# A change to a kernel

A Trainium2 kernel in raw Bass. Each change is traced through the code before it is run; then its result is given, and at the end why.

## The inputs

From the reference program:

~~~python
D_MODEL = 1024
BATCH = 1
SEQ = 512
DEPTH = 1
CHUNK = 64
ROPE_THETA = 10000.0
EPS = 1e-6
RET_HEADS = 4
RET_DK = 64
RET_DV = 128
SWA_Q_HEADS = 8
SWA_KV_HEADS = 2
SWA_HD = 64
SWA_WINDOW = 128
SWA_WINDOW_CHUNKS = SWA_WINDOW // CHUNK
HG_HEADS = 4
HG_DK = 128
HG_DV = 128
HG_BLOCK = 16
MEM_LEN = 256
MEM_HEADS = 4
MEM_HD = 128
D_FF = 2816
CONV_W = 3
N_BRANCH = 3
BRANCH_W = 512
IN_SIZES = (RET_HEADS * RET_DK, RET_HEADS * RET_DK, RET_HEADS * RET_DV, RET_HEADS * RET_DV,
            SWA_Q_HEADS * SWA_HD, SWA_KV_HEADS * SWA_HD, SWA_KV_HEADS * SWA_HD,
            HG_HEADS * HG_DK, HG_HEADS * HG_DK, HG_HEADS * HG_DV, HG_HEADS * HG_DV,
            N_BRANCH * D_MODEL)
IN_COLS = sum(IN_SIZES)
kernel_name = "hybrid_ret_swa_hgrn2_block"
_drawn_inputs = setup_inputs
def setup_inputs(seed: int = 0) -> dict:
    key = jax.random.key(seed)
    ks = jax.random.split(key, 24)
    f32 = jnp.float32
    def w(k, shape, fan_in):
        return jax.random.normal(k, shape, f32) * (fan_in ** -0.5)
    def gain(k, shape):
        return 1.0 + 0.02 * jax.random.normal(k, shape, f32)
    positions = (jnp.arange(SEQ, dtype=jnp.int32)[None, :]
                 + CHUNK * jax.random.randint(ks[2], (BATCH, 1), 0, 64, dtype=jnp.int32))
    return {
        "x": jax.random.normal(ks[0], (BATCH, SEQ, D_MODEL), f32),
        "mem": jax.random.normal(ks[1], (BATCH, MEM_LEN, D_MODEL), f32),
        "positions": positions,
        "norm_mix_g": gain(ks[3], (DEPTH, D_MODEL)),
        "w_in": w(ks[4], (DEPTH, D_MODEL, IN_COLS), D_MODEL),
        "swa_sinks": 0.5 * jax.random.normal(ks[5], (DEPTH, SWA_Q_HEADS), f32),
        "hg_lb_logits": jax.random.normal(ks[6], (DEPTH, HG_HEADS * HG_DK), f32),
        "hg_norm_g": gain(ks[7], (DEPTH, HG_HEADS * HG_DV)),
        "w_branch": w(ks[8], (DEPTH, N_BRANCH, BRANCH_W, D_MODEL), BRANCH_W),
        "w_out": w(ks[9], (DEPTH, D_MODEL, D_MODEL), D_MODEL),
        "norm_mem_g": gain(ks[10], (DEPTH, D_MODEL)),
        "mem_norm_g": gain(ks[11], (DEPTH, D_MODEL)),
        "w_mq": w(ks[12], (DEPTH, D_MODEL, MEM_HEADS * MEM_HD), D_MODEL),
        "w_mkv": w(ks[13], (DEPTH, D_MODEL, 2 * MEM_HEADS * MEM_HD), D_MODEL),
        "w_mo": w(ks[14], (DEPTH, MEM_HEADS * MEM_HD, D_MODEL), MEM_HEADS * MEM_HD),
        "norm_ffn_g": gain(ks[15], (DEPTH, D_MODEL)),
        "w_up": w(ks[16], (DEPTH, D_MODEL, 2 * D_FF), D_MODEL),
        "conv_w": w(ks[17], (DEPTH, CONV_W, 2 * D_FF), CONV_W),
        "conv_b": 0.01 * jax.random.normal(ks[18], (DEPTH, 2 * D_FF), f32),
        "w_down": w(ks[19], (DEPTH, D_FF, D_MODEL), D_FF),
        "final_norm_g": gain(ks[20], (D_MODEL,)),
    }
def setup_inputs(seed=0):
    import zlib
    import numpy as np
    out = dict(_drawn_inputs(seed))
    spreads = {}
    factors = {'norm_mix_g': 3.476,
     'swa_sinks': 64.0,
     'hg_norm_g': 8.0,
     'norm_mem_g': 8.0,
     'mem_norm_g': 8.0,
     'norm_ffn_g': 13.243,
     'conv_b': 26.127,
     'final_norm_g': 8.663}
    for name, (base, spread) in spreads.items():
        noise = np.random.default_rng([zlib.crc32(name.encode()), seed]).standard_normal(out[name].shape)
        drawn = base * np.exp(spread * noise) if base else spread * noise
        out[name] = __import__('jax').numpy.asarray(drawn.astype(out[name].dtype))
    for name, factor in factors.items():
        out[name] = (out[name] * factor).astype(out[name].dtype)
    return out
~~~

## The kernel

This version passes the check below. Parts that the changes do not touch are left out, as marked.

~~~python
from contextlib import ExitStack
import numpy as np
import concourse.bass as bass
from concourse import mybir
ALU = mybir.AluOpType
ACT = mybir.ActivationFunctionType
F32 = mybir.dt.float32
F32R = mybir.dt.float32r
I32 = mybir.dt.int32
U32 = mybir.dt.uint32
AX_X = mybir.AxisListType.X
P = 128
D = 1024
S = 512
KD = D // P
NT = S // P
EPS = 1e-6
L = 64
BR = 512
KB = BR // P
FF = 2816
KF = FF // P
M = 256
MT = M // P
H = 4
# ... lines 26 to 30 left out
PAIRS = [C_HF, C_HF + 256, C_HQ, C_HQ + 256, C_HI, C_HI + 256, C_HO, C_HO + 256,
         C_RQ, C_RK, C_RV, C_RV + 256, C_RG, C_RG + 256, C_SQ, C_SQ + 256, C_SK]
N_G0 = len(PAIRS)
N_G1 = N_G0 + KD
N_LINE = N_G1 + 2
# ... lines 36 to 43 stand in the diff
KH = KF // 2
K_ID = 0
# ... lines 46 to 49 left out
R_CONV = 0
R_GAIN = 4 * 2 * KF
R_HG = R_GAIN + 5 * KD
R_ALL = R_HG + 2 * H
G_MIX, G_MEM, G_MEMN, G_FFN, G_FIN = (R_GAIN + KD * i for i in range(5))
# ... lines 55 to 58 left out
        scale = 2.0 ** (11 - int(np.floor(np.log2(abs(rest)))))
# ... lines 60 to 63 left out
class Slot:
    def __init__(self, c, i=None, per=0):
        self.c, self.i, self.per = c, i, per
        self.s = c % 2
    def __add__(self, k):
        return Slot(self.c + k, self.i, self.per)
    def n(self, k=0):
        return self.c + k if self.i is None else self.i * self.per + (self.c + k)
    def loads(self):
        c = 32 * (self.c // 2 + 1)
        return c if self.i is None else self.i * (16 * self.per) + c
# ... lines 75 to 77 left out
    def sig(self, ins, sem=None):
        sem = self.own if sem is None else sem
        ins.then_inc(sem, 1)
        self.last = sem
        self.count[sem.name] = self.count.get(sem.name, 0) + 1
    def settle(self):
        n = self.count[self.last.name]
        per = self.per.get(self.last.name, 0)
        self.eng.wait_ge(self.last, n if self.i is None or not per else self.i * per + n)
    def enter(self, i, per):
        self.i, self.per, self.base = i, {s.name: k for s, k in per}, dict(self.count)
    def leave(self, turns):
        for name, n in self.count.items():
            k = n - self.base.get(name, 0)
            assert k == self.per.get(name, 0), (name, k)
            self.count[name] = n + k * (turns - 1)
        self.i, self.per = None, {}
def hybrid_layer(nc, x, mem, positions, norm_mix_g, w_in, swa_sinks, hg_lb_logits, hg_norm_g, w_branch,
# ... lines 96 to 98 left out
    with ctx:
        KIB = 1024
# ... lines 101 to 108 left out
        hH = fixed("hH", [P, KD, S], F32R)
        hL = fixed("hL", [P, KD, S], F32R)
# ... lines 111 to 113 left out
        ident = fixed("ident", [P, P])
        ones = fixed("ones", [P, 8])
        par = fixed("par", [P, R_ALL])
        rstd_row = fixed("rstd_row", [P, S])
        rstd = fixed("rstd", [P, 2 * NT])
# ... lines 119 to 122 left out
        U = [U0, U0 + 8 * KIB] + [A + 8 * KIB * i for i in range(6)]
        U_AT = A + 48 * KIB
        U_R = U_AT + 20 * KIB
        U_C = U_R + 16 * KIB
# ... lines 127 to 151 left out
        xtok = at("xtok", U_R, [P, NT, D])
        junk = at("junk", U[0], [P, D])
        rows_conv = at("rows_conv", U[2], [2 * KF, 4, P])
        rows_gain = at("rows_gain", U[2] + 2 * KIB, [KD, 5, P])
        rows_hg = at("rows_hg", U[2] + 5 * KIB, [H, 2, P])
# ... lines 157 to 189 left out
        sP = [at("sP0", U[7], [P, 16, P]), at("sP1", U_AT, [P, 16, P])]
# ... lines 191 to 200 left out
        sqr = at("sqr", U_C + 8 * KIB, [P, S])
        ssqT = at("ssqT", U[4] + 4 * KIB, [P, S])
        memtok = at("memtok", U[4], [P, MT, D])
        mjunk = at("mjunk", U_AT + 8 * KIB, [P, D])
        memH = at("memH", U_C + 10 * KIB, [P, KD, M], F32R)
        memL = at("memL", U[6], [P, KD, M], F32R)
        mkT = at("mkT", U_AT + 16 * KIB, [P, H, M])
        mV = at("mV", U[4], [P, MT, BR])
        mq = at("mq", U[5], [P, H, S])
        mP = [at(f"mP{i}", U[7] + 4 * KIB * i, [P, NT, M]) for i in range(2)]
        mPT = [at(f"mPT{i}", U[2] + 4 * KIB * i, [P, MT, S]) for i in range(2)]
        moH = at("moH", U[3], [P, H, S], F32R)
        moL = at("moL", U_AT, [P, H, S], F32R)
        actH = at("actH", A, [P, KF, S], F32R)
        actL = at("actL", A + 44 * KIB, [P, KF, S], F32R)
        B = A + 88 * KIB
        za = at("za", B, [P, S + 2])
        zu = at("zu", B + 2080, [P, S + 2])
        ca = at("ca", B + 4160, [P, S])
        cu = at("cu", B + 4160 + 2 * KIB, [P, S])
        prod = at("prod", B + 4160 + 4 * KIB, [P, S])
        fsq = at("fsq", B + 4160 + 6 * KIB, [P, S])
        xg = at("xg", B + 4160 + 8 * KIB, [P, S])
        ssqF = at("ssqF", B + 4160 + 10 * KIB, [P, S])
        assert B + 4160 + 12 * KIB <= nc.sbuf_usable_end
        otok = at("otok", H_AT, [P, NT, D])
        ps = ctx.enter_context(nc.psum_tensor("ps", [P, 8, S], F32))
# ... lines 228 to 235 stand in the diff
         lb_exp, ang_ready, sin_ready, wide_ready, tab_out, tab_ready) = sems(
             "set_up att_zero par_T par_ready std_ready rstd_ready xT_out h_hi h_ready row_out lb_arg "
             "lb_exp ang_ready sin_ready wide_ready tab_out tab_ready")
        (hg_sig, hg_arg, hg_ln, hg_G, hg_eG, hg_e16, hg_qs, hg_qin, hg_enG, hg_diff, hg_ed, hg_kq, hg_og,
         lev_out, lev_kq, lev_taken, hg_o, hg_sq, hg_ms, hg_std, hg_rs, hg_row, hg_yf, hg_hi, yc_ready) = sems(
# ... lines 241 to 246 left out
        g_in, g_sig, mix_sum, mix_hi, mix_ready = sems("g_in g_sig mix_sum mix_hi mix_ready")
        m_std, m_rs, m_norm, m_T, m_hi, m_ready = sems("m_std m_rs m_norm m_T m_hi m_ready")
        x_new, x_hi, x_sq, x_lo, x_acc, n_ms, n_std, n_rs, n_row, n_ready = sems(
            "x_new x_hi x_sq x_lo x_acc n_ms n_std n_rs n_row n_ready")
        a_sc, a_max, a_exp, a_prob, a_T, a_PT, a_o, a_hi, a_ready = sems(
            "a_sc a_max a_exp a_prob a_T a_PT a_o a_hi a_ready")
        f_conv, f_silu, f_prod, f_hi, f_ready = sems("f_conv f_silu f_prod f_hi f_ready")
        o_new, o_sq, o_g, o_acc, o_T, o_tok, o_ms, o_std, o_rs, o_fin = sems(
            "o_new o_sq o_g o_acc o_T o_tok o_ms o_std o_rs o_fin")
        block = ctx.enter_context(nc.Block())
        @block.sync
        def _(sp):
# ... lines 259 to 268 left out
            def load_pair(n, w, c0):
                v = raw[n.s][:, :].rearrange("p (k c) -> p k c", k=KD)
                load(n, *((v[:, k:k + 4, :], w[:, k:k + 4, bass.ds(c0, 256)]) for k in (0, 4)))
# ... lines 272 to 281 left out
            def load_down(n, j, half):
                v = raw[n.s][:, 0:KH * P].rearrange("p (k c) -> p k c", k=KH)
# ... lines 284 to 292 stand in the diff
            sp.dma_start(rows_gain[:, 3, :], norm_ffn_g[0].rearrange("(k p) -> k p", p=P)).then_inc(par_in, 16)
            sp.dma_start(rows_gain[:, 4, :], final_norm_g.rearrange("(k p) -> k p", p=P)).then_inc(par_in, 16)
            sp.dma_start(rows_hg[:, 0, :], hg_norm_g[0].rearrange("(k p) -> k p", p=P)).then_inc(par_in, 16)
            sp.dma_start(rows_hg[:, 1, :], hg_lb_logits[0].rearrange("(k p) -> k p", p=P)).then_inc(par_in, 16)
            sp.dma_start(rows_conv[:, 0:3, :],
                         conv_w[0].rearrange("j (k p) -> k j p", p=P)).then_inc(par_in, 16)
# ... lines 299 to 325 left out
            with sp.Fori(0, KD // 2) as i:
                for k in range(2):
                    load_gate(Slot(N_G2 + k, i, 2), 1, i * 2 + k)
# ... lines 329 to 337 stand in the diff
                for k in range(2):
                    load_mo(Slot(N_MO + k, i, 2), i * 512 + 256 * k)
            with sp.Fori(0, KF // 2) as i:
# ... lines 341 to 346 left out
            for t in range(NT):
                sp.wait_ge(o_fin, t + 1)
                sp.dma_start(osrc[:, t, :], otok[:, t, :]).then_inc(out_done, 16)
            sp.wait_ge(out_done, 16 * NT)
        @block.gpsimd
# ... lines 352 to 363 stand in the diff
            def enter(n, banks=True):
                pe.wait_ge(lo_ready, n.n(1))
                if banks and n.c >= 2:
                    pe.wait_ge(taken, n.n(-1))
# ... lines 368 to 383 stand in the diff
                vh, vl = weights(n, None, KD, 256)
                for t in range(tiles):
                    b = 2 * n.s + (t // 2 if tiles == NT else t)
                    c0 = 256 * (t % 2) if tiles == NT else 0
                    f = slice(P * t, P * t + P)
# ... lines 389 to 395 stand in the diff
                last.then_inc(done, 1)
            def rows_of(cols, bank, done):
                for t in range(NT):
                    last = pe.matmul(ps[:, bank, P * t:P * t + P], cols[:, t:t + 1].to_broadcast([P, P]), ident[:, :],
                                     start=True, stop=True)
                last.then_inc(done, 1)
            def column_sums(groups, bank, done):
                for c, tiles in enumerate(groups):
                    for m, a in enumerate(tiles):
# ... lines 405 to 423 stand in the diff
                    for h in range(H):
                        f = slice(P * i, P * i + P)
                        last = pe.matmul(ps[:, 4 + i, P * h:P * h + P], ks[:, h, f], hgQ[:, h, f],
                                         start=True, stop=True)
                    last.then_inc(lev_out, 1)
# ... lines 429 to 455 left out
            def s_values(hf):
# ... lines 457 to 464 left out
                last.then_inc(s_o, 1)
            def job(n):
                if n == 0:
                    pe.wait_ge(rstd_ready, 1)
# ... lines 469 to 475 stand in the diff
                    pe.wait_ge(tab_ready, 2)
                    for i in range(NT):
                        for h in range(H):
                            f = slice(P * i, P * i + P)
                            last = pe.matmul(ps[:, 4 + i, P * h:P * h + P], hgK[:, h, f], hgQ[:, h, f],
# ... lines 481 to 549 left out
                elif n in (22, 24):
                    hf = (n - 22) // 2
                    pe.wait_ge(s_arg, 2)
                    pe.wait_ge(s_prob, hf + 1)
# ... lines 554 to 560 stand in the diff
                    pe.wait_ge(s_PT, 4 * hf + 4)
                    s_values(hf)
                elif n == 26:
# ... lines 564 to 570 stand in the diff
                n = Slot(c)
# ... lines 572 to 578 stand in the diff
                    tile_product(n, 0, KD, 256, 0, KD, hH, hL, first_done)
# ... lines 580 to 599 left out
            with pe.Fori(0, KD // 2) as i:
# ... lines 601 to 607 stand in the diff
                vh, vl = weights(n, None, KD, 256)
                for e in range(2):
# ... lines 610 to 630 stand in the diff
                for t in range(NT):
                    last = pe.matmul(ps[:, 4 + t // 2, 256 * (t % 2):256 * (t % 2) + 256], mq[:, h, P * t:P * t + P],
                                     mkT[:, h, :], start=True, stop=True)
                last.then_inc(a_sc, 1)
            def a_transposes(h):
                pe.wait_ge(a_prob, h + 1)
# ... lines 637 to 682 stand in the diff
            with pe.Fori(0, KF // 2 - 1) as i:
                for k in range(2):
                    up(Slot(N_UP + 2 + k, i, 2))
            def down_half(n, q, half):
                enter(n, banks=False)
                vh, vl = weights(n, None, KH, P)
                product(ps[:, 4 + q, :],
                        [(vh[:, k, :], vl[:, k, :], actH[:, KH * half + k, :], actL[:, KH * half + k, :])
                         for k in range(KH)], slot_done, start=half == 0, stop=half == 1)
            def back(m, q):
# ... lines 693 to 699 stand in the diff
                    pe.wait_ge(o_new, m.n(-1))
# ... lines 701 to 717 left out
        def _(act):
            q = Order(act, act_step)
            def do(out_ap, in_ap, fn, sem=None, **kw):
                q.sig(act.activation(out_ap, in_ap, fn, **kw), sem)
            def hi(n, width=2048):
                act.wait_ge(raw_in[n.s], n.loads())
# ... lines 724 to 742 stand in the diff
            do(trig[:, 0], ang[:, :, :], ACT.Sin, sin_ready, scale=0.5)
# ... lines 744 to 748 left out
            def job(n):
# ... lines 750 to 824 left out
                if n == 25:
# ... lines 826 to 833 left out
                    for t in range(MT):
                        do(memtok[:, t, :], memtok[:, t, :], ACT.Copy, m_norm if t else None,
                           scale=memst[:, 4 + t:5 + t])
            def gate_sigmoid(n):
# ... lines 838 to 844 stand in the diff
            for b in range(4):
                act.wait_ge(m_T, b + 1)
                for e in range(2):
                    do(memH[:, 2 * b + e, :], ps[:, 4 + b, 256 * e:256 * e + 256], ACT.Copy, m_hi,
                       scale=par[:, G_MEMN + 2 * b + e:G_MEMN + 2 * b + e + 1])
# ... lines 850 to 881 left out
            for c in range(4):
                n = Slot(N_OUT + c)
# ... lines 884 to 896 stand in the diff
                if h >= 2:
                    act.wait_ge(a_T, 2 * h - 2)
                for t in range(NT):
                    do(mP[h % 2][:, t, :], ps[:, 4 + t // 2, 256 * (t % 2):256 * (t % 2) + 256], ACT.Exp,
                       a_exp if t == NT - 1 else None, scale=scale, bias=mstat[:, 1, h, t:t + 1],
                       accum_out=mstat[:, 2, h, t:t + 1])
            def a_transposed(h):
                for m in range(MT):
                    act.wait_ge(a_T, 2 * h + m + 1)
                    if h >= 2:
                        act.wait_ge(a_o, h - 1)
# ... lines 908 to 953 stand in the diff
                if m.c:
                    act.wait_ge(o_acc, m.n())
                do(fsq[:, :], xT[:, bass.ds(m.n(), 1), :], ACT.Square, o_sq)
            def to_frames(m, qq):
                act.wait_ge(o_T, m.n(1))
                do(otok[:, :, bass.ds(m.n() * P, P)], ps[:, 6 + qq, :].rearrange("p (t d) -> p t d", t=NT), ACT.Copy,
# ... lines 960 to 970 stand in the diff
            down_tile(Slot(1), 1)
# ... lines 972 to 983 left out
        def _(dve):
            q = Order(dve, dve_step)
            def tt(out_ap, a, b, op, sem=None):
                q.sig(dve.tensor_tensor(out_ap, a, b, op), sem)
# ... lines 988 to 990 left out
            def stt(out_ap, a, s, b, op0, op1, sem=None):
                q.sig(dve.scalar_tensor_tensor(out_ap, a, s, b, op0, op1), sem)
            def copy(out_ap, a, sem=None):
                q.sig(dve.tensor_copy(out_ap, a), sem)
            def lo(n, width=2048):
                dve.wait_ge(hi_ready, n.n(1))
                tt(wL[n.s][:, 0:width], raw[n.s][:, 0:width], wH[n.s][:, 0:width].bitcast(F32), ALU.subtract, lo_ready)
            q.sig(dve.memset(ones[:, :], 1.0))
            q.sig(dve.memset(restart[:, :], 1.0))
            q.settle()
# ... lines 1001 to 1017 stand in the diff
            for t in range(NT):
# ... lines 1019 to 1042 left out
            def read_T(n, dst0, dst1):
                for e, (dst, ready, sem) in enumerate(((dst0, first_done, None), (dst1, slot_done, taken))):
                    dve.wait_ge(ready, n.n(1))
                    tt(dst, ps[:, 2 * n.s + e, :], rstd_row[:, :], ALU.mult, sem)
# ... lines 1047 to 1250 left out
            def gate_out(n, dst, sem=taken):
                dve.wait_ge(slot_done, n.n(1))
                dve.wait_ge(g_sig, n.n(1 - N_G0))
                tt(dst, gate[n.s][:, :], ps[:, 2 * n.s + 1, :], ALU.mult, sem)
            pairs = {0: (hgF, 0), 1: (hgF, 2), 2: (hgQ, 0), 3: (hgQ, 2), 6: (hgO, 0), 7: (hgO, 2), 8: (rqk, 0),
# ... lines 1256 to 1262 stand in the diff
                    read_T(n, t[:, e, :], t[:, e + 1, :])
                elif c in (4, 5):
# ... lines 1265 to 1319 left out
            def new_x(n, c, e, gain):
# ... lines 1321 to 1328 left out
                g = e.n(gain if gain == G_MEM else gain - KD)
# ... lines 1330 to 1348 stand in the diff
                for e in range(2):
                    new_x(n, e, Slot(2 * c + e), G_MEM)
            def read_keys(n, h):
                for e in range(2):
                    dve.wait_ge((first_done, slot_done)[e], n.n(1))
                    copy(mkT[:, h + e, :], ps[:, 2 * n.s + e, 0:M], taken if e else None)
# ... lines 1355 to 1358 left out
            def a_maximum(h):
                dve.wait_ge(a_sc, h + 1)
                q.sig(dve.reduce_max(mstat[:, 0, h, :], ps[:, 4:6, :].rearrange("p b (t m) -> p (b t) m", t=2), AX_X))
                q.settle()
                ts(mstat[:, 1, h, :], mstat[:, 0, h, :], -float(P) ** -0.5, None, ALU.mult, sem=a_max)
            def a_normed(h):
                dve.wait_ge(a_exp, h + 1)
                q.sig(dve.reciprocal(mstat[:, 3, h, :], mstat[:, 2, h, :]))
                q.settle()
                tt(mP[h % 2][:, :, :], mP[h % 2][:, :, :], mstat[:, 3, h, :].unsqueeze(2).to_broadcast([P, NT, M]),
# ... lines 1369 to 1416 stand in the diff
                q.settle()
# ... lines 1418 to 1425 stand in the diff
                tt(prod[:, :], ca[:, :], cu[:, :], ALU.mult, f_prod)
            def ffn_lower(n):
                dve.wait_ge(f_hi, n.n(1 - N_UP))
                j = bass.ds(n.n(-N_UP), 1)
                tt(actL[:, j, :], prod[:, :], actH[:, j, :].bitcast(F32), ALU.subtract, f_ready)
# ... lines 1431 to 1456 stand in the diff
                tt(t, t, ps[:, 4 + qq, :], ALU.add, o_new)
                if m.c:
                    dve.wait_ge(o_T, m.n())
                q.settle()
                ts(xg[:, :], t, par[:, bass.ds(m.n(G_FIN), 1)], None, ALU.mult, sem=o_g)
# ... lines 1462 to 1512 left out
~~~

## The check

Each version is built for the chip and then run in the instruction-level simulator with its race detector on. The run must end, and the outputs must be finite and agree with the reference within bounds. A version can fail by a data race, a semaphore race, a deadlock, NaN or inf, wrong values, a read of memory that it has not written, or a refusal by the build. The simulator fills memory that was never written with NaN and refuses most reads of bytes that still belong to an earlier tile.

## Change 1, to the kernel above

~~~diff
--- before.py
+++ after.py
@@ -36,8 +36,8 @@
 N_G2 = N_G1 + KD
 N_OUT = N_G2 + KD
 N_MK = N_OUT + 4
-N_MQ = N_MK + 2
-N_MV = N_MQ + 2
+N_MQ = N_MK + 1
+N_MV = N_MK + 4
 N_MO = N_MV + 2
 N_UP = N_MO + 4
 N_DN = N_UP + KF
@@ -228,8 +228,9 @@
         def sems(names):
             return [ctx.enter_context(nc.semaphore(name)) for name in names.split()]
         raw_in = sems("raw_in0 raw_in1")
-        ident_in, const_in, x_in, par_in, mem_in, x2_in, out_done = sems(
-            "ident_in const_in x_in par_in mem_in x2_in out_done")
+        x_in = sems("x_in0 x_in1 x_in2 x_in3")
+        ident_in, const_in, par_in, mem_in, x2_in, out_done = sems(
+            "ident_in const_in par_in mem_in x2_in out_done")
         hi_ready, lo_ready, first_done, slot_done, taken = sems("hi_ready lo_ready first_done slot_done taken")
         dve_step, act_step, pool_step = sems("dve_step act_step pool_step")
         (set_up, att_zero, par_T, par_ready, std_ready, rstd_ready, xT_out, h_hi, h_ready, row_out, lb_arg,
@@ -284,9 +285,10 @@
                 load(n, *((v[:, a:b, :], wdn[:, KH * half + a:KH * half + b, bass.ds(j * P, P)])
                           for a, b in ((0, 6), (6, KH))))
             xsrc = x[0].rearrange("(t p) d -> p t d", p=P)
+            sp.dma_start(xtok[:, 0, :], xsrc[:, 0, :]).then_inc(x_in[0], 16)
             sp.dma_start(ident[:, :], consts[:, K_ID:K_ID + P]).then_inc(ident_in, 16)
-            for t in range(NT):
-                sp.dma_start(xtok[:, t, :], xsrc[:, t, :]).then_inc(x_in, 16)
+            for t in range(1, NT):
+                sp.dma_start(xtok[:, t, :], xsrc[:, t, :]).then_inc(x_in[t], 16)
             sp.dma_start(rows_gain[:, 0, :], norm_mix_g[0].rearrange("(k p) -> k p", p=P)).then_inc(par_in, 16)
             sp.dma_start(rows_gain[:, 1, :], norm_mem_g[0].rearrange("(k p) -> k p", p=P)).then_inc(par_in, 16)
             sp.dma_start(rows_gain[:, 2, :], mem_norm_g[0].rearrange("(k p) -> k p", p=P)).then_inc(par_in, 16)
@@ -329,9 +331,8 @@
             for c in range(4):
                 load_pair(Slot(N_OUT + c), wout, 256 * c)
             for c in range(2):
-                load_pair(Slot(N_MK + c), wmkv, 256 * c)
-            for c in range(2):
-                load_pair(Slot(N_MQ + c), wmq, 256 * c)
+                load_pair(Slot(N_MK + 2 * c), wmkv, 256 * c)
+                load_pair(Slot(N_MQ + 2 * c), wmq, 256 * c)
             for c in range(2):
                 load_pair(Slot(N_MV + c), wmkv, BR + 256 * c)
             with sp.Fori(0, 2) as i:
@@ -352,12 +353,25 @@
         def _(pool):
             for i in range(NT):
                 pool.memset(att[i][:, :, :], 0.0).then_inc(att_zero, 1)
+            pool.wait_ge(m_T, 4)
+            for k in range(2 * KD):
+                pool.wait_ge(x_sq, k + 1)
+                if k % KD == 0:
+                    if k:
+                        pool.wait_ge(n_ms, 1)
+                    pool.tensor_copy(ssqT[:, :], sqr[:, :]).then_inc(x_acc, 1)
+                else:
+                    pool.wait_ge(x_acc, k)
+                    pool.tensor_tensor(ssqT[:, :], ssqT[:, :], sqr[:, :], ALU.add).then_inc(x_acc, 1)
         @block.tensor
         def _(pe):
-            def product(out_ap, terms, done=None, start=True, stop=True):
-                passes = [(a, b) for lh, ll, rh, rl in terms for a, b in ((lh, rh), (lh, rl), (ll, rh))]
-                for m, (a, b) in enumerate(passes):
-                    last = pe.matmul(out_ap, a, b, start=start and m == 0, stop=stop and m == len(passes) - 1)
+            def product(out_ap, terms, done=None, start=True, stop=True, ready=None, first=1):
+                for k, (lh, ll, rh, rl) in enumerate(terms):
+                    if ready is not None:
+                        pe.wait_ge(ready, first + k)
+                    for m, (a, b) in enumerate(((lh, rh), (lh, rl), (ll, rh))):
+                        last = pe.matmul(out_ap, a, b, start=start and k + m == 0,
+                                         stop=stop and m == 2 and k == len(terms) - 1)
                 if done is not None:
                     last.then_inc(done, 1)
                 return last
@@ -368,16 +382,16 @@
             def weights(n, k, kt, cols):
                 return (wH[n.s][:, 0:kt * cols].rearrange("p (k c) -> p k c", k=kt),
                         wL[n.s][:, 0:kt * cols].rearrange("p (k c) -> p k c", k=kt))
-            def tile_product(n, c, kt, cols, k0, k1, xh, xl, done, xk0=0, width=S):
+            def tile_product(n, c, kt, cols, k0, k1, xh, xl, done, xk0=0, width=S, ready=None, first=1):
                 vh, vl = weights(n, None, kt, cols)
                 b = 2 * n.s + c
                 cc = P * c if cols > P else 0
                 product(ps[:, b, 0:width],
                         [(vh[:, k, cc:cc + P], vl[:, k, cc:cc + P], xh[:, k - xk0, 0:width], xl[:, k - xk0, 0:width])
-                         for k in range(k0, k1)], done)
-            def pair_T(n, xh, xl, kt=KD, width=S):
+                         for k in range(k0, k1)], done, ready=ready, first=first)
+            def pair_T(n, xh, xl, kt=KD, width=S, ready=None, first=1):
                 enter(n)
-                tile_product(n, 0, kt, 256, 0, kt, xh, xl, first_done, 0, width)
+                tile_product(n, 0, kt, 256, 0, kt, xh, xl, first_done, 0, width, ready, first)
                 tile_product(n, 1, kt, 256, 0, kt, xh, xl, slot_done, 0, width)
             def pair_V(n, xh, xl, tiles=NT):
                 enter(n)
@@ -389,7 +403,7 @@
                     done = {tiles // 2 - 1: first_done, tiles - 1: slot_done}.get(t)
                     product(ps[:, b, c0:c0 + 256],
                             [(xh[:, k, f], xl[:, k, f], vh[:, k, :], vl[:, k, :]) for k in range(KD)], done)
-            def transposes(bank, blocks, done):
+            def transposes(blocks, done):
                 for out_ap, in_ap in blocks:
                     k = in_ap.shape[0]
                     last = pe.transpose(out_ap, in_ap, ident[0:k, 0:k])
@@ -405,19 +419,26 @@
                         last = pe.matmul(ps[:, bank, c:c + 1], a, ones[:, 0:1], start=m == 0,
                                          stop=m == len(tiles) - 1)
                 last.then_inc(done, 1)
+            def x_tile(t, k):
+                return pe.transpose(ps[:, k, P * t:P * t + P], xtok[:, t, P * k:P * k + P], ident[:, :])
             pe.wait_ge(ident_in, 16)
-            pe.wait_ge(par_in, 9 * 16)
-            blocks = [(ps[:, 0, R_CONV + 2 * KF * i:R_CONV + 2 * KF * (i + 1)], rows_conv[:, i, :]) for i in range(4)]
-            blocks += [(ps[:, 0, R_GAIN + KD * i:R_GAIN + KD * (i + 1)], rows_gain[:, i, :]) for i in range(5)]
-            blocks += [(ps[:, 0, R_HG + H * i:R_HG + H * (i + 1)], rows_hg[:, i, :]) for i in range(2)]
-            transposes(0, blocks, par_T)
-            pe.wait_ge(x_in, 16 * NT)
-            for k in range(KD):
-                b = (k + 1) % 8
-                if b == 0:
-                    pe.wait_ge(par_ready, 1)
-                transposes(b, [(ps[:, b, P * t:P * t + P], xtok[:, t, P * k:P * k + P]) for t in range(NT)], xT_out)
-            pe.wait_ge(h_ready, KD)
+            for t in range(NT):
+                pe.wait_ge(x_in[t], 16)
+                for k in range(KD - 1):
+                    last = x_tile(t, k)
+                    if t == NT - 1:
+                        last.then_inc(xT_out, 1)
+                if t == 0:
+                    pe.wait_ge(par_in, 9 * 16)
+                    blocks = [(ps[:, KD - 1, R_CONV + 2 * KF * i:R_CONV + 2 * KF * (i + 1)], rows_conv[:, i, :])
+                              for i in range(4)]
+                    blocks += [(ps[:, KD - 1, R_GAIN + KD * i:R_GAIN + KD * (i + 1)], rows_gain[:, i, :]) for i in range(5)]
+                    blocks += [(ps[:, KD - 1, R_HG + H * i:R_HG + H * (i + 1)], rows_hg[:, i, :]) for i in range(2)]
+                    transposes(blocks, par_T)
+            pe.wait_ge(par_ready, 1)
+            for t in range(NT):
+                last = x_tile(t, KD - 1)
+            last.then_inc(xT_out, 1)
             def levels(li, ks, banks_free):
                 for i in range(NT):
                     pe.wait_ge(lev_taken, banks_free + i + 1)
@@ -469,7 +490,7 @@
                     rows_of(rstd, 4, row_out)
                     pe.wait_ge(wide_ready, 1)
                     for i in range(2):
-                        transposes(5 + i, [(ps[:, 5 + i, P * t:P * t + P],
+                        transposes([(ps[:, 5 + i, P * t:P * t + P],
                                             wide[:, i, t].rearrange("p q f -> p (q f)")) for t in range(NT)], tab_out)
                 elif n == 5:
                     pe.wait_ge(hg_kq, 2)
@@ -554,7 +575,7 @@
                     if hf:
                         pe.wait_ge(yb_ready, 1)
                     for b in range(4):
-                        transposes(4 + b, [(ps[:, 4 + b, P * (u % 4):P * (u % 4) + P], sP[hf][:, u, :])
+                        transposes([(ps[:, 4 + b, P * (u % 4):P * (u % 4) + P], sP[hf][:, u, :])
                                            for u in range(4 * b, 4 * b + 4)], s_T)
                 elif n in (23, 25):
                     hf = (n - 23) // 2
@@ -564,7 +585,7 @@
                     pe.wait_ge(m_norm, 1)
                     pe.wait_ge(yb_ready, 2)
                     for b in range(4):
-                        transposes(4 + b, [(ps[:, 4 + b, 256 * e + P * t:256 * e + P * t + P],
+                        transposes([(ps[:, 4 + b, 256 * e + P * t:256 * e + P * t + P],
                                             memtok[:, t, P * (2 * b + e):P * (2 * b + e) + P])
                                            for e in range(2) for t in range(MT)], m_T)
             for c in range(N_G0):
@@ -572,7 +593,7 @@
                 if c in (4, 5, 10, 11):
                     pair_V(n, hH, hL)
                 elif c < N_G0 - 1:
-                    pair_T(n, hH, hL)
+                    pair_T(n, hH, hL, ready=None if c else h_ready)
                 else:
                     enter(n)
                     vh, vl = weights(n, None, KD, 256)
@@ -601,7 +622,6 @@
                 for k in range(2):
                     gate_and_branch(Slot(N_G2 + k, i, 2), ybH, ybL)
             pe.wait_ge(x2_in, 16)
-            pe.wait_ge(mix_ready, KD)
             for c in range(4):
                 n = Slot(N_OUT + c)
                 enter(n)
@@ -610,21 +630,11 @@
                     o = ps[:, 2 * n.s + e, :]
                     d0 = P * (2 * c + e)
                     product(o, [(vh[:, k, P * e:P * e + P], vl[:, k, P * e:P * e + P], mixH[:, k, :], mixL[:, k, :])
-                                for k in range(KD)], stop=False)
+                                for k in range(KD)], stop=False, ready=None if c or e else mix_ready)
                     for t in range(NT):
                         last = pe.matmul(o[:, P * t:P * t + P], xtok2[:, t, d0:d0 + P], ident[:, :], start=False,
                                          stop=t == NT - 1)
                     last.then_inc((first_done, slot_done)[e], 1)
-            pe.wait_ge(m_ready, KD // 2)
-            pair_T(Slot(N_MK), memH, memL, width=M)
-            pe.wait_ge(x_acc, KD)
-            column_sums([[ssqT[:, P * t:P * t + P]] for t in range(NT)], 4, n_ms)
-            pair_T(Slot(N_MK + 1), memH, memL, width=M)
-            pe.wait_ge(n_rs, 1)
-            rows_of(rstd, 5, n_row)
-            pe.wait_ge(x_lo, KD)
-            pair_T(Slot(N_MQ), hH, hL)
-            pair_T(Slot(N_MQ + 1), hH, hL)
             def a_scores(h):
                 if h:
                     pe.wait_ge(a_exp, h)
@@ -637,46 +647,72 @@
                 if h:
                     pe.wait_ge(a_PT, 2 * h)
                 for m in range(MT):
-                    transposes(6 + m, [(ps[:, 6 + m, P * t:P * t + P], mP[h % 2][:, t, P * m:P * m + P])
+                    transposes([(ps[:, 6 + m, P * t:P * t + P], mP[h % 2][:, t, P * m:P * m + P])
                                        for t in range(NT)], a_T)
             def a_values(h):
                 pe.wait_ge(a_PT, 2 * h + 2)
                 for m in range(MT):
-                    last = pe.matmul(ps[:, h, :], mV[:, m, P * h:P * h + P], mPT[h % 2][:, m, :], start=m == 0,
+                    last = pe.matmul(ps[:, h ^ 2, :], mV[:, m, P * h:P * h + P], mPT[h % 2][:, m, :], start=m == 0,
                                      stop=m == MT - 1)
                 last.then_inc(a_o, 1)
-            pe.wait_ge(taken, N_MV)
+            pe.wait_ge(m_ready, KD // 2)
+            pair_T(Slot(N_MK), memH, memL, width=M)
+            pe.wait_ge(x_acc, KD)
+            column_sums([[ssqT[:, P * t:P * t + P]] for t in range(NT)], 4, n_ms)
+            pair_T(Slot(N_MQ), hH, hL, ready=x_lo)
+            pe.wait_ge(n_rs, 1)
+            rows_of(rstd, 5, n_row)
+            pair_T(Slot(N_MK + 2), memH, memL, width=M)
+            pe.wait_ge(taken, N_MQ + 1)
             pe.wait_ge(n_ready, 1)
             a_scores(0)
+            n = Slot(N_MQ + 2)
+            enter(n)
+            tile_product(n, 0, KD, 256, 0, KD, hH, hL, first_done)
+            a_scores(1)
+            tile_product(n, 1, KD, 256, 0, KD, hH, hL, slot_done)
+            a_transposes(0)
             pair_V(Slot(N_MV), memH, memL, MT)
-            a_scores(1)
-            a_transposes(0)
-            pair_V(Slot(N_MV + 1), memH, memL, MT)
+            pe.wait_ge(taken, N_MV)
             a_scores(2)
             a_transposes(1)
+            pair_V(Slot(N_MV + 1), memH, memL, MT)
+            a_scores(3)
             pe.wait_ge(taken, N_MO)
             a_values(0)
-            a_scores(3)
             a_transposes(2)
             a_values(1)
             a_transposes(3)
             a_values(2)
             a_values(3)
-            pe.wait_ge(a_ready, H)
-            with pe.Fori(0, 2) as i:
-                for k in range(2):
-                    pair_T(Slot(N_MO + k, i, 2), moH, moL, KB)
-            pe.wait_ge(x_lo, 2 * KD)
-            def up(n):
+            for c in range(4):
+                n = Slot(N_MO + c)
+                if c == 0:
+                    enter(n)
+                    pe.wait_ge(a_ready, 2)
+                    vh, vl = weights(n, None, KB, 256)
+                    for heads in (range(H - 1), (H - 1,)):
+                        for e, done in ((0, first_done), (1, slot_done)):
+                            e = slice(P * e, P * e + P)
+                            last = H - 1 in heads
+                            product(ps[:, 2 * n.s + e.start // P, :],
+                                    [(vh[:, k, e], vl[:, k, e], moH[:, k, :], moL[:, k, :]) for k in heads],
+                                    done if last else None, start=not last, stop=last, ready=a_ready,
+                                    first=heads[0] + 1)
+                else:
+                    if c == 1:
+                        pe.wait_ge(a_ready, H)
+                    pair_T(n, moH, moL, KB)
+            def up(n, ready=None, first=1, then=None):
                 enter(n)
-                vh, vl = weights(n, None, KD, 256)
-                for e, done in ((0, first_done), (1, slot_done)):
-                    product(ps[:, 2 * n.s + e, :],
-                            [(vh[:, k, P * e:P * e + P], vl[:, k, P * e:P * e + P], hH[:, k, :], hL[:, k, :])
-                             for k in range(KD)], done)
-            up(Slot(N_UP))
-            pe.wait_ge(x_acc, 2 * KD)
-            column_sums([[ssqT[:, P * t:P * t + P]] for t in range(NT)], 4, n_ms)
+                tile_product(n, 0, KD, 256, 0, KD, hH, hL, first_done, ready=ready, first=first)
+                if then is not None:
+                    then()
+                tile_product(n, 1, KD, 256, 0, KD, hH, hL, slot_done)
+            def sums():
+                pe.wait_ge(x_acc, 2 * KD)
+                column_sums([[ssqT[:, P * t:P * t + P]] for t in range(NT)], 4, n_ms)
+            up(Slot(N_UP), x_lo, KD + 1, sums)
             pe.wait_ge(n_rs, 2)
             rows_of(rstd, 5, n_row)
             up(Slot(N_UP + 1))
@@ -693,7 +729,7 @@
                 pe.wait_ge(o_g, m.n(1))
                 if m.c >= 2:
                     pe.wait_ge(o_tok, m.n(-1))
-                transposes(6 + q, [(ps[:, 6 + q, P * t:P * t + P], xg[:, P * t:P * t + P]) for t in range(NT)], o_T)
+                transposes([(ps[:, 6 + q, P * t:P * t + P], xg[:, P * t:P * t + P]) for t in range(NT)], o_T)
             def down_tile(m, q):
                 n = Slot(N_DN + 2 * m.c, m.i, 2 * m.per)
                 if m.c >= 2:
@@ -724,19 +760,21 @@
                 if n.c >= 2:
                     act.wait_ge(slot_done, n.n(-1))
                 do(wH[n.s][:, 0:width], raw[n.s][:, 0:width], ACT.Copy, hi_ready)
+            act.wait_ge(par_ready, 1)
+            for k in range(KD):
+                if k == 1:
+                    hi(Slot(0))
+                act.wait_ge(xT_out, k + 1)
+                do(hH[:, k, :], ps[:, k, :], ACT.Copy, h_hi, scale=par[:, G_MIX + k:G_MIX + k + 1])
+            hi(Slot(1))
             act.wait_ge(set_up, 1)
             for t in range(NT):
-                act.wait_ge(x_in, 16 * NT)
+                act.wait_ge(x_in[t], 16)
                 if t:
                     q.settle()
                 do(junk[:, :], xtok[:, t, :], ACT.Square, accum_out=ssq[:, t:t + 1])
             q.settle()
             do(rstd[:, NT:2 * NT], ssq[:, 0:NT], ACT.Sqrt, std_ready, scale=1.0 / D, bias=eps[:, 0:1])
-            act.wait_ge(par_ready, 1)
-            for k in range(KD):
-                act.wait_ge(xT_out, k + 1)
-                do(hH[:, k, :], ps[:, (k + 1) % 8, :], ACT.Copy, h_hi, scale=par[:, G_MIX + k:G_MIX + k + 1])
-            hi(Slot(0))
             act.wait_ge(lb_arg, 1)
             do(lbt[:, 1, :], lbt[:, 0, :], ACT.Exp, lb_exp)
             act.wait_ge(ang_ready, 1)
@@ -838,7 +876,8 @@
                 act.wait_ge(g_in, n.n(1 - N_G0))
                 do(gate[n.s][:, :], gate[n.s][:, :], ACT.Sigmoid, g_sig)
             for c in range(N_LINE):
-                hi(Slot(c + 1), 2048 if c + 1 < N_G0 else 12 * P)
+                if c:
+                    hi(Slot(c + 1), 2048 if c + 1 < N_G0 else 12 * P)
                 job(c)
                 if c >= N_G0:
                     gate_sigmoid(Slot(c))
@@ -884,13 +923,12 @@
                 hi(n + 1)
                 for e in range(2):
                     new_x(n.n(1 - N_OUT) if e == 0 else n.n(1), e, Slot(2 * c + e), G_MEM)
-            hi(Slot(N_MK + 1))
+            hi(Slot(N_MQ))
             act.wait_ge(n_ms, 1)
             do(rstd[:, NT:2 * NT], ps[:, 4, 0:NT], ACT.Sqrt, n_std, scale=1.0 / D, bias=eps[:, 0:1])
-            hi(Slot(N_MQ))
-            hi(Slot(N_MQ + 1))
+            hi(Slot(N_MK + 2))
+            hi(Slot(N_MQ + 2))
             hi(Slot(N_MV))
-            hi(Slot(N_MV + 1))
             scale = float(P) ** -0.5
             def a_exps(h):
                 act.wait_ge(a_max, h + 1)
@@ -908,46 +946,44 @@
                     do(mPT[h % 2][:, m, :], ps[:, 6 + m, :], ACT.Copy, a_PT)
             def a_upper(h):
                 act.wait_ge(a_o, h + 1)
-                do(moH[:, h, :], ps[:, h, :], ACT.Copy, a_hi)
+                do(moH[:, h, :], ps[:, h ^ 2, :], ACT.Copy, a_hi)
             a_exps(0)
+            a_exps(1)
+            hi(Slot(N_MV + 1))
+            a_transposed(0)
             hi(Slot(N_MO), 4 * 256)
-            a_exps(1)
-            a_transposed(0)
             a_exps(2)
             a_transposed(1)
+            hi(Slot(N_MO + 1), 4 * 256)
+            a_exps(3)
             a_upper(0)
-            a_exps(3)
             a_transposed(2)
             a_upper(1)
             a_transposed(3)
             a_upper(2)
             a_upper(3)
-            with act.Fori(0, 2) as i:
-                q.enter(i, [(hi_ready, 2), (x_hi, 4), (x_sq, 4)])
-                for k in range(2):
-                    n = Slot(N_MO + k, i, 2)
-                    hi(n + 1, 2048 if k else 4 * 256)
-                    for e in range(2):
-                        new_x(n.n(1 - N_MO + 4) if e == 0 else n.n(1), e, Slot(KD + 2 * k + e, i, 4), G_FFN)
-                q.leave(2)
+            for c in range(4):
+                n = Slot(N_MO + c)
+                if c:
+                    hi(n + 1, 2048 if c == 3 else 4 * 256)
+                for e in range(2):
+                    new_x(n.n(1 - N_MO + 4) if e == 0 else n.n(1), e, Slot(KD + 2 * c + e), G_FFN)
             def ffn(n):
                 act.wait_ge(f_conv, n.n(1 - N_UP))
                 do(ca[:, :], ca[:, :], ACT.Silu, f_silu)
+                hi(n + 2)
                 act.wait_ge(f_prod, n.n(1 - N_UP))
                 do(actH[:, bass.ds(n.n(-N_UP), 1), :], prod[:, :], ACT.Copy, f_hi)
             hi(Slot(N_UP + 1))
             act.wait_ge(n_ms, 2)
             do(rstd[:, NT:2 * NT], ps[:, 4, 0:NT], ACT.Sqrt, n_std, scale=1.0 / D, bias=eps[:, 0:1])
             ffn(Slot(N_UP))
-            hi(Slot(N_UP + 2))
             ffn(Slot(N_UP + 1))
             turns = KF // 2 - 1
             with act.Fori(0, turns) as i:
                 q.enter(i, [(hi_ready, 2), (f_silu, 2), (f_hi, 2)])
                 for k in range(2):
-                    n = Slot(N_UP + 2 + k, i, 2)
-                    hi(n + 1)
-                    ffn(n)
+                    ffn(Slot(N_UP + 2 + k, i, 2))
                 q.leave(turns)
             def result(m, qq):
                 act.wait_ge(o_new, m.n(1))
@@ -960,11 +996,12 @@
                    o_tok)
             def down_tile(m, qq):
                 n = Slot(N_DN + 2 * m.c, m.i, 2 * m.per)
-                hi(n + 1, KH * P)
+                if m.c < KD - 1:
+                    hi(n + 2, KH * P)
                 if m.c:
                     to_frames(m + -1, 1 - qq)
                 if m.c < KD - 1:
-                    hi(n + 2, KH * P)
+                    hi(n + 3, KH * P)
                 result(m, qq)
             act.wait_ge(f_ready, KF)
             down_tile(Slot(0), 0)
@@ -1001,17 +1038,19 @@
             q.sig(dve.memset(restart[:, :].rearrange("p (n t) -> p n t", t=HG_T)[:, :, 0:1], 0.0))
             q.sig(dve.memset(eps[:, :], EPS), set_up)
             dve.wait_ge(par_T, 1)
-            copy(par[:, :], ps[:, 0, 0:R_ALL], par_ready)
+            copy(par[:, :], ps[:, KD - 1, 0:R_ALL], par_ready)
             q.settle()
             logits = par[:, R_HG + H:R_HG + 2 * H]
             tt(lbt[:, 0, :], logits, logits, ALU.subtract, lb_arg)
+            for k in range(KD):
+                if k == 1:
+                    lo(Slot(0))
+                dve.wait_ge(h_hi, k + 1)
+                stt(hL[:, k, :], ps[:, k, :], par[:, G_MIX + k:G_MIX + k + 1], hH[:, k, :].bitcast(F32),
+                    ALU.mult, ALU.subtract, h_ready)
+            lo(Slot(1))
             dve.wait_ge(std_ready, 1)
             q.sig(dve.reciprocal(rstd[:, 0:NT], rstd[:, NT:2 * NT]), rstd_ready)
-            for k in range(KD):
-                dve.wait_ge(h_hi, k + 1)
-                stt(hL[:, k, :], ps[:, (k + 1) % 8, :], par[:, G_MIX + k:G_MIX + k + 1], hH[:, k, :].bitcast(F32),
-                    ALU.mult, ALU.subtract, h_ready)
-            lo(Slot(0))
             dve.wait_ge(const_in, 8 * 16)
             copy(posf[:, :], posi[:, :])
             q.settle()
@@ -1256,7 +1295,8 @@
                      9: (rqk, 2), 12: (rG, 0), 13: (rG, 2), 14: (sq, 0), 15: (sq, 2)}
             for c in range(N_G0):
                 n = Slot(c)
-                lo(n + 1, 2048 if c + 1 < N_G0 else 12 * P)
+                if c:
+                    lo(n + 1, 2048 if c + 1 < N_G0 else 12 * P)
                 job(c)
                 if c in pairs:
                     t, e = pairs[c]
@@ -1330,19 +1370,13 @@
                 dve.wait_ge(x_hi, e.n(1))
                 stt(hL[:, bass.ds(j, 1), :], t, par[:, bass.ds(g, 1)], hH[:, bass.ds(j, 1), :].bitcast(F32), ALU.mult,
                     ALU.subtract, x_lo)
-                dve.wait_ge(x_sq, e.n(1))
-                tt(ssqT[:, :], ssqT[:, :], sqr[:, :], ALU.add, x_acc)
-            def norm_columns(k, last):
+            def norm_columns(k):
                 dve.wait_ge(n_std, k)
                 q.sig(dve.reciprocal(rstd[:, 0:NT], rstd[:, NT:2 * NT]), n_rs)
-                if last:
-                    return
             def norm_row(k):
                 dve.wait_ge(n_row, k)
                 copy(rstd_row[:, :], ps[:, 5, :], n_ready)
                 q.settle()
-            q.sig(dve.memset(ssqT[:, :], 0.0))
-            q.settle()
             for c in range(4):
                 n = Slot(N_OUT + c)
                 lo(n + 1)
@@ -1369,48 +1403,44 @@
                    ALU.mult, a_prob)
             def a_lower(h):
                 dve.wait_ge(a_hi, h + 1)
-                tt(moL[:, h, :], ps[:, h, :], moH[:, h, :].bitcast(F32), ALU.subtract, a_ready)
-            lo(Slot(N_MK + 1))
-            norm_columns(1, False)
+                tt(moL[:, h, :], ps[:, h ^ 2, :], moH[:, h, :].bitcast(F32), ALU.subtract, a_ready)
+            lo(Slot(N_MQ))
+            norm_columns(1)
             read_keys(Slot(N_MK), 0)
-            lo(Slot(N_MQ))
-            read_keys(Slot(N_MK + 1), 2)
+            lo(Slot(N_MK + 2))
             norm_row(1)
-            lo(Slot(N_MQ + 1))
             read_T(Slot(N_MQ), mq[:, 0, :], mq[:, 1, :])
+            lo(Slot(N_MQ + 2))
+            read_keys(Slot(N_MK + 2), 2)
+            a_maximum(0)
             lo(Slot(N_MV))
-            read_T(Slot(N_MQ + 1), mq[:, 2, :], mq[:, 3, :])
+            a_normed(0)
+            a_maximum(1)
+            a_normed(1)
+            read_T(Slot(N_MQ + 2), mq[:, 2, :], mq[:, 3, :])
             lo(Slot(N_MV + 1))
-            a_maximum(0)
             read_values(Slot(N_MV), 0)
-            a_normed(0)
+            a_maximum(2)
             lo(Slot(N_MO), 4 * 256)
-            a_maximum(1)
+            a_normed(2)
             read_values(Slot(N_MV + 1), 256)
-            a_normed(1)
-            a_maximum(2)
-            a_normed(2)
-            a_lower(0)
             a_maximum(3)
+            lo(Slot(N_MO + 1), 4 * 256)
             a_normed(3)
-            a_lower(1)
-            a_lower(2)
-            a_lower(3)
-            q.sig(dve.memset(ssqT[:, :], 0.0))
-            q.settle()
-            with dve.Fori(0, 2) as i:
-                q.enter(i, [(lo_ready, 2), (x_new, 2), (taken, 2), (x_lo, 4), (x_acc, 4)])
-                for k in range(2):
-                    n = Slot(N_MO + k, i, 2)
-                    lo(n + 1, 2048 if k else 4 * 256)
-                    for e in range(2):
-                        new_x(n, e, Slot(KD + 2 * k + e, i, 4), G_FFN)
-                q.leave(2)
-            def conv(n, e):
-                z, c = (za, ca) if e == 0 else (zu, cu)
+            for h in range(H):
+                a_lower(h)
+            for c in range(4):
+                n = Slot(N_MO + c)
+                if c:
+                    lo(n + 1, 2048 if c == 3 else 4 * 256)
+                for e in range(2):
+                    new_x(n, e, Slot(KD + 2 * c + e), G_FFN)
+            def up_read(n, e):
+                z = (za, zu)[e]
                 dve.wait_ge((first_done, slot_done)[e], n.n(1))
                 tt(z[:, 2:S + 2], ps[:, 2 * n.s + e, :], rstd_row[:, :], ALU.mult, taken if e else None)
-                q.settle()
+            def conv(n, e):
+                z, c = ((za, ca), (zu, cu))[e]
                 def tap(j):
                     return par[:, bass.ds(n.n(R_CONV + 2 * KF * j + KF * e - N_UP), 1)]
                 ts(c[:, :], z[:, 2:S + 2], tap(2), tap(3), ALU.mult, ALU.add)
@@ -1418,8 +1448,17 @@
                 stt(c[:, :], z[:, 1:S + 1], tap(1), c[:, :], ALU.mult, ALU.add)
                 q.settle()
                 stt(c[:, :], z[:, 0:S], tap(0), c[:, :], ALU.mult, ALU.add, f_conv if e == 0 else None)
-            def ffn(n):
+            def ffn(n, split=True, lower=True):
+                up_read(n, 0)
+                q.settle()
                 conv(n, 0)
+                if lower:
+                    ffn_lower(n + -1)
+                up_read(n, 1)
+                if split:
+                    lo(n + 2)
+                else:
+                    q.settle()
                 conv(n, 1)
                 dve.wait_ge(f_silu, n.n(1 - N_UP))
                 q.settle()
@@ -1431,26 +1470,21 @@
             q.sig(dve.memset(za[:, 0:2], 0.0))
             q.sig(dve.memset(zu[:, 0:2], 0.0))
             lo(Slot(N_UP + 1))
-            norm_columns(2, False)
+            norm_columns(2)
             norm_row(2)
-            ffn(Slot(N_UP))
-            lo(Slot(N_UP + 2))
-            ffn_lower(Slot(N_UP))
+            ffn(Slot(N_UP), lower=False)
             ffn(Slot(N_UP + 1))
             turns = KF // 2 - 1
             with dve.Fori(0, turns) as i:
                 q.enter(i, [(lo_ready, 2), (taken, 2), (f_conv, 2), (f_prod, 2), (f_ready, 2), (dve_step, 12)])
                 for k in range(2):
-                    n = Slot(N_UP + 2 + k, i, 2)
-                    lo(n + 1)
-                    ffn_lower(n + -1)
-                    ffn(n)
+                    ffn(Slot(N_UP + 2 + k, i, 2))
                 q.leave(turns)
             def down_tile(m, qq):
                 n = Slot(N_DN + 2 * m.c, m.i, 2 * m.per)
-                lo(n + 1, KH * P)
                 if m.c < KD - 1:
                     lo(n + 2, KH * P)
+                    lo(n + 3, KH * P)
                 j = m.n()
                 t = xT[:, bass.ds(j, 1), :]
                 dve.wait_ge(slot_done, n.n(2))
~~~

### Trace

1. The diff, hunk by hunk.
- Constants: N_MK=45, N_MQ=46, N_MV=49, N_MO=51; keys and queries alternate over slots 45 to 48.
- Semaphores: `x_in` becomes four. SP: `xtok[:, 0]` is loaded first, and `wmkv`/`wmq` loads alternate.
- Pool: sums `sqr` into `ssqT`, signalling `x_acc`.
- PE helpers: per-term `ready` waits; `transposes` drops its bank argument.
- PE start: x tiles go to banks 0 to 7, parameters to bank 7.
- PE middle: per-term `mix_ready`, `x_lo`, `a_ready`; attention is reordered; `a_values` uses bank `h ^ 2`; MO is unrolled; `up` takes `then`.
- ACT: hH and `hi` move before the squares; attention and MO reordered; `hi(n + 2)` moves into `ffn`.
- DVE: bank 7 for `par`; early `lo`; `ssqT` work removed; attention reordered; `conv` split into `up_read` and `conv`; `lo(n + 2)` inside `ffn`; down-projection lookahead changed.

2. Start-up banks. Can slot 0 overwrite a transpose still being read? Slot 0, column 0 writes bank 0 after `h_ready` 1, which DVE signals after its read of bank 0, itself after `h_hi` 1 from ACT. Column 1 writes bank 1 only after column 0 has waited for `h_ready` 8. Bank 7 gets x only after `par_ready`, and `par_ready` follows `copy(par[:, :], ps[:, KD - 1, 0:R_ALL], par_ready)`. `rows_of(rstd, 4, row_out)` needs `rstd_ready`, which DVE now signals after all eight `stt`. These close.

3. Start-up order. ACT does hH 0, `hi(0)`, hH 1 to 7, `hi(1)`, squares. DVE does hL 0, `lo(0)`, hL 1 to 7, `lo(1)`, then `std_ready`. No cycle is visible: `hi(0)` and `hi(1)` need only the first loads, whose SP lines are left out. The loops skip c=0 on both engines, so no slot is converted twice.

4. Pool sum. Does `ssqT` meet `memtok`? `ssqT` is U[4]+4 KiB to 6 KiB, inside memtok's 8 KiB, but `pool.wait_ge(m_T, 4)` puts it after the transposes. `mV` takes U[4] to 4 KiB and does not meet it. At k=0 and k=8 a copy initialises the sum; `n_ms` 1 protects the first sum's read. The wait `x_acc` k orders each add after the previous one, also across Q7 cores. Both operands are SBUF, legal for GpSimd. ACT's wait before rewriting `sqr` is left out.

5. DVE no longer waits `x_sq`. Could phase two rewrite xT under ACT's Square? `norm_columns(1)` waits `n_std`, which follows `n_ms`, `x_acc` 8 and `x_sq` 8. Before the FFN, `n_ms` 2 follows `x_acc` 16 likewise, so `ca` may reuse `sqr` bytes and actH may reuse `ssqT`.

6. Attention, by hand. PE: 45, sums, 46, row, 47, `taken` 47, scores 0, 48 column 0, scores 1, 48 column 1, transposes 0, 49, `taken` 49, scores 2. DVE after `read_T(46)` does `lo(48)`, `read_keys(47)`, maximum 0, `lo(49)`, normed 0, maximum 1, normed 1, `read_T(48)`, `lo(50)`, values 49, maximum 2. `hi(48)` needs `slot_done` 47, `hi(49)` 48 and `hi(50)` 49; all come from PE products already reached. Scores 1 needs `a_exp` 1, which ACT gives before `exps(1)`. Scores 3 needs `a_exp` 3, and `exps(2)` needs `a_T` 2. `hi(52)` needs `slot_done` 51 from slot 50, which precedes scores 3. No cycle.

7. `a_values` banks are 2, 3, 0, 1, after `taken` 51 has emptied slots 49 and 50. MO slot 51 uses banks 2 and 3; `a_ready` 2 says heads 0 and 1 have been read out. Heads 0 to 2 open the group with `start`, head 3 closes it without, in separate banks per column. Slot 52 waits `a_ready` 4 before banks 0 and 1. Closed.

8. FFN weights. Slots 55 and 56 are ready before `ffn(55)`; each `ffn(n)` prepares n+2, so slots 75 and 76 prepare 77 and 78, the first two down halves. `down_tile` m=0 prepares 79 and 80, and m=6 prepares 91 and 92; m=7 prepares none. `hi(n + 2)` waits `slot_done` of slot n, and DVE has `slot_done` of n at `up_read(n, 1)`. No deadlock. DVE's own signals are 1+2+3 per slot, 12 per turn, agreeing with `(dve_step, 12)`.

9. Same-engine hazards in `ffn`. Column 0: `up_read(n, 0)`, `q.settle()`, `conv(n, 0)`; ordered. Column 1: `tt(z[:, 2:S + 2], ...)` writes zu with `taken`. Then `if split: lo(n + 2)` issues `dve.wait_ge(hi_ready, ...)` and one `tt` on raw and wL. Then `conv(n, 1)` begins with `ts(c[:, :], z[:, 2:S + 2], ...)`, reading zu. The `q.settle()` that stood after the write now stands only in the `else`, and every call leaves `split=True`. What orders the read after the write?

10. Does the `hi_ready` wait carry it? ACT issues `hi(n + 2)` after `f_conv` and its Silu, and waits only `raw_in` and `slot_done`. `f_conv` comes from `conv(n, 0)`, before zu is written. So `hi_ready` can be reached with the zu write in flight. At n=55 it is `hi_ready` 58, at a middle slot 66 it is 69, at 76 it is 79; none depends on `taken`. The first semaphore to cover the write is the settle inside `conv`, after the first `ts`.

11. Does the intervening `lo` suffice? The Trainium skill, in VectorE: DVE Perf Modes, says the DRAIN does not make a same-engine read-after-write safe, and reports that one intervening DVE op removed the stale read as measured. That is a chip measurement, not a semaphore order; the same page says the vendor's compiler wants a semaphore. How the detector treats a gap of one instruction is not shown. The old code settled right after `memset(ssqT)`, even with other DVE work before its use, which fits a detector that needs a wait at any distance.

12. Weighing. Start-up, Pool, attention, MO and weight lookahead close on printed waits. The one place without an order is zu, on every slot: written by `up_read(n, 1)`, read by the first `ts` of `conv(n, 1)`. The values would probably be right, so a race report is likelier than wrong numbers. The forecast is a data race on zu in the first `ffn`, with a real chance that the intervening `lo` is accepted.

Verdict before the run: it fails with a data race (chance of passing: 42 in 100).

### Result

The version failed with a data race.

~~~text
RaceCondition: Single-core race (core 0)
READ(zu_159) without proper synchronization with prior op WRITE(zu_159) which is DVE instruction #411, but this READ is only synchronized with DVE instructions through #410.
Prior Instruction I-5461 : DVE TensorTensor wait:S[slot_done]>=56 out=[dt.float32@zu_159_set+2:[[514, 128], [1, 512]]] in=[dt.float32@ps_set+1536:[[4096, 128], [1, 512]], dt.float32@rstd_row_60_set:[[512, 128], [1, 512]]] op=AluOpType.mult  update:S[taken]++1
Current Instruction I-5464 : DVE TensorScalarPtr out=[dt.float32@cu_161_set:[[512, 128], [1, 512]]] in=[dt.float32@zu_159_set+2:[[514, 128], [1, 512]], dt.float32@par_59_set+110:[[224, 128], [1, 1]], dt.float32@par_59_set+154:[[224, 128], [1, 1]]] op0=AluOpType.mult reverse0=False op1=AluOpType.add reverse1=False apply_transpose=False is_tensor_scalar_addr=False is_scalar_tensor_tensor=False is_tensor_tensor_scan=False negate_second_output=False  update:S[dve_step]++1
~~~

## Trying a fix

Steps 9 and 10 found this fault: WRITE #411, waiting `slot_done` 56, is `up_read(n, 1)` of slot 55, and the READ at `zu` offset 2 with `par` columns 110 and 154 is the first `ts` of `conv(n, 1)`. DVE progress is known only through #410. The split path needs its own settle.

~~~diff
--- before.py
+++ after.py
@@ -1458,6 +1458,5 @@
                 if split:
                     lo(n + 2)
-                else:
-                    q.settle()
+                q.settle()
                 conv(n, 1)
                 dve.wait_ge(f_silu, n.n(1 - N_UP))
~~~

After `lo(n + 2)` the settle waits for its `lo_ready` count. That instruction follows the `zu` write on DVE, so its completion should cover #411, just as the later `f_conv` covered DVE through #410. In the loop `lo_ready` is entered with 2 per turn, matching the two calls, and no signal is added. The early `lo` stays. A hidden fault could remain in the later FFN turns or the changed down-projection lookahead, whose lines are partly left out. Chance of passing: 86 in 100.

The patched version passed the check.

The run confirms that the settle closes the reported race and that no later fault stops the check; the patched version was not run on a chip. The patch cures the fault with a real completion wait. It also makes the first `ts` of `conv(n, 1)` wait for `lo(n + 2)`, which the read of zu does not need. A `q.settle()` straight after `up_read(n, 1)` would wait for the zu write alone; it was not tried.

## Why change 1 failed

The rule comes from the message: a DVE read must be synchronized with the earlier DVE write of the same bytes, and queue order alone does not count.

In the kernel before change 1, `conv` held `q.settle()` directly after the write, waiting on `taken` for the second column.

By the Trainium skill's measurement (VectorE: DVE Perf Modes), one intervening DVE op already removed such stale reads, and `lo` is one. A chip would thus likely be unharmed (not run); the message reports a missing order, not a stale value.

The trace in hindsight. Steps 9 and 10 decided it, and both hold: the first found the write of zu with no settle before its read, the second that the `hi_ready` wait reaches back only to `f_conv`.

Step 11 left open whether the detector accepts a gap of one instruction; the result settles that it does not. Steps 3 and 4 rested in part on left-out lines, for the first loads and for ACT's wait before rewriting `sqr`. The trace named no second fault, and the patched version met none in the check.

To carry over. When a settle is moved out of a helper and other work is put between a DVE write and a DVE read of the same buffer, follow each wait in between back to its increment and check that it covers the write itself, not merely the instruction before it.
